# A change to a kernel

A Trainium2 kernel in raw Bass for eight cores. Each change is traced through the code before it is run; then its result is given, and at the end why.

## The inputs

From the reference program:

~~~python
D_MODEL = 1024
BATCH = 1
SEQ = 512
DEPTH = 2
N_MIXERS = 2
HEAD_DIM = 64
N_HEADS = D_MODEL // HEAD_DIM
DILATED_GROUPS = ((128, 1), (512, 4), (2048, 16))
N_GROUPS = len(DILATED_GROUPS)
ROPE_THETA = 500000.0
ROPE_DIM = HEAD_DIM // 4
BLK = 64
CONV_WIDTH = 3
FFN_HIDDEN = -(-8 * D_MODEL // (3 * 256)) * 256
NORM_EPS = 1e-6
NEG_INF = -1e30
kernel_name = "hybrid_dilated_attn_shortconv_adaln_encoder"
_drawn_inputs = setup_inputs
def setup_inputs(seed: int = 0) -> dict:
    key = jax.random.key(seed)
    ks = jax.random.split(key, 16)
    D, F = D_MODEL, FFN_HIDDEN
    n_a = (DEPTH + N_MIXERS - 1) // N_MIXERS
    n_b = DEPTH // N_MIXERS
    nrm = lambda k, shape, fan: jax.random.normal(k, shape, jnp.float32) * (fan ** -0.5)
    return {
        "x": jax.random.normal(ks[0], (BATCH, SEQ, D), jnp.float32),
        "c": jax.random.normal(ks[1], (BATCH, D), jnp.float32),
        "attn_w_qkv": nrm(ks[2], (n_a, D, N_GROUPS * 3 * D), D),
        "attn_w_o": nrm(ks[3], (n_a, D, D), D),
        "conv_w_in": nrm(ks[4], (n_b, D, 3 * D), D),
        "conv_w": nrm(ks[5], (n_b, CONV_WIDTH, D), CONV_WIDTH),
        "conv_w_out": nrm(ks[6], (n_b, D, D), D),
        "ada_w": nrm(ks[7], (DEPTH, D, 6 * D), D),
        "ada_b": 0.02 * jax.random.normal(ks[8], (DEPTH, 6 * D), jnp.float32),
        "norm_mix_g": 1.0 + 0.02 * jax.random.normal(ks[9], (DEPTH, D), jnp.float32),
        "norm_ffn_g": 1.0 + 0.02 * jax.random.normal(ks[10], (DEPTH, D), jnp.float32),
        "ffn_w_in": nrm(ks[11], (DEPTH, D, 2 * F), D),
        "ffn_w_out": nrm(ks[12], (DEPTH, F, D), F),
        "final_g": 1.0 + 0.02 * jax.random.normal(ks[13], (D,), jnp.float32),
    }
def setup_inputs(seed=0):
    import zlib
    import numpy as np
    out = dict(_drawn_inputs(seed))
    spreads = {}
    factors = {'norm_ffn_g': 2.885, 'norm_mix_g': 3.16, 'final_g': 2.779}
    for name, (base, spread) in spreads.items():
        noise = np.random.default_rng([zlib.crc32(name.encode()), seed]).standard_normal(out[name].shape)
        drawn = base * np.exp(spread * noise) if base else spread * noise
        out[name] = __import__('jax').numpy.asarray(drawn.astype(out[name].dtype))
    for name, factor in factors.items():
        out[name] = (out[name] * factor).astype(out[name].dtype)
    return out
~~~

## The kernel

This version passes the check below. Parts that the changes do not touch are left out, as marked.

~~~python
from contextlib import ExitStack
import numpy as np
import concourse.bass as bass
from concourse import mybir
F32 = mybir.dt.float32
F32R = mybir.dt.float32r
ALU = mybir.AluOpType
ACT = mybir.ActivationFunctionType
AXIS = mybir.AxisListType
P = 128
CORES = 8
D = 1024
S = 512
KT = D // P
F = 2816
FT = F // P
DH = 64
HEADS = D // DH
GROUPS = 3
EPS = 1e-6
SCALE = DH ** -0.5
NEG = -1e30
OWN = S // CORES
T = OWN + 2
REACH = 64
DILATION = (1, 4, 16)
GROUP_ORDER = (1, 2, 0)
CLASSES = 4
PER = S // CLASSES
ROWS = P // CLASSES
FROM, NQ = 16, 17
TQ = CLASSES * NQ
W0 = CLASSES * 49
CHUNK0 = W0 // 2
LEFT = CLASSES * FROM + 1
NEAR = W0 // CLASSES
AS = slice(FROM, FROM + NQ)
KLEN = {1: S, 2: S, 0: W0}
KCOL = {1: 0, 2: S, 0: 2 * S}
KEYS = 2 * S + W0
SCOL = {1: 0, 2: PER, 0: 2 * PER}
SCORES = 2 * PER + W0
QUARTERS = 4
QF = D // QUARTERS
SLAB = KT * QF
HALF = D // 2
QHEADS = HEADS // QUARTERS
RING, MORE = 7, 13
HI = 2
ARING = 5
HEAD_SLOTS = (2, 3, 4, 5)
JOBS = 12
FIRST_JOBS = 2
JOB_VEC = (1, 0, 2, 3, 4, 5, 7, 6, 8, 9, 10, 11)
QUERIES = (("Q", 1), ("Q", 2), ("Q", 0))
VALUE_SLABS = (("V", 1), ("V", 2))
QUARTER_SLABS = (("Q", 1), ("K", 0), ("Q", 2), ("Q", 0), ("V", 0), ("K", 1), ("K", 2))
QUARTER_SLABS_LAST = (("Q", 1), ("K", 1), ("Q", 2), ("K", 0), ("Q", 0), ("K", 2))
TILES = (("Q", 1, 0), ("K", 0, 0), ("Q", 2, 0), ("K", 0, 1), ("Q", 0, 0), ("V", 0, 0),
         *(("K", g, part) for g in (1, 2) for part in (0, 1)))
TILES_LAST = (("Q", 1, 0), ("K", 1, 0), ("Q", 2, 0), ("K", 0, 0), ("Q", 0, 0), ("K", 2, 0),
              *(("K", g, 1) for g in (1, 0, 2)), ("V", 0, 0))
NT = len(TILES)
def qkv_stream():
    order = []
    for q in range(QUARTERS):
        last = q == QUARTERS - 1
        order += [(what, g, q) for what, g in (QUARTER_SLABS_LAST if last else QUARTER_SLABS)]
        if q:
            order += [(what, g, q - 1) for what, g in VALUE_SLABS]
        if last:
            order += [(what, g, q) for what, g in (("V", 0), *VALUE_SLABS)]
    return order
STREAM = qkv_stream()
SLAB_OF = {slab: n for n, slab in enumerate(STREAM)}
QKV_SLABS = len(STREAM)
ALL_TILES = TILES * (QUARTERS - 1) + TILES_LAST
QKV_TILES = len(ALL_TILES)
WO = QKV_SLABS
PAIRS = FT // 2
FFN0 = WO + QUARTERS
CONV_IN = FFN0 + 3 * PAIRS
CONV_OUT = CONV_IN + 3 * QUARTERS
FFN1 = CONV_OUT + QUARTERS
SLABS = FFN1 + 3 * PAIRS
FFNS = (FFN0, FFN1)
def ffn_order():
    order = []
    for t in range(PAIRS):
        order += [("gate", t), ("up", t)] + ([("down", t - 1)] if t else [])
    return order + [("down", PAIRS - 1)]
FFN_ORDER = ffn_order()
FFN_AT = {slab: i for i, slab in enumerate(FFN_ORDER)}
SPLIT_SLABS = (("K", 1), ("K", 2))
SPLITS = [n for n in range(QKV_SLABS) if STREAM[n][:2] in SPLIT_SLABS]
SPLIT_NO = {n: i for i, n in enumerate(SPLITS)}
COLUMN_BANKS = 4
DOWN_BANK = 4
NORM_BANK = 6
SBANK, PTBANK, XBANK, OBANK, QBANK = 2, 4, 5, 7, 7
YBANKS = (4, 5, 6)
SH1, SC1, G1, SH2, SC2, G2 = (KT * n for n in range(6))
L1 = 6 * KT
GATES = (G1, G2, L1 + G1, L1 + G2)
SHIFTS = (SH2, L1 + SH1, L1 + SH2)
SCALES = (SC1, SC2, L1 + SC1, L1 + SC2)
ALL_T, OWN_T = slice(0, T), slice(1, OWN + 1)
COLS = (ALL_T, ALL_T, OWN_T, OWN_T)
GROUPS_OF = (QUARTERS, 2, QUARTERS, 2)
BEFORE = (0, 4, 6, 10)
SLOT_CHUNKS = ((0, 0, 0, 0, 0, 2, 1, 1, 1, 1), *((1, 0, 1, 1, 2, 3, 4, 3, 4, 3),) * 2, (1, 0, 1, 3, 2, 3, 3, 3, 4, 0),
               (0, 3, 3, 2, 2))
CHUNKS = [divmod(c, KT) for c in range(JOBS * KT)]
CHUNK_SLOT = [slot for slot, n in enumerate(sum(SLOT_CHUNKS, ())) for _ in range(n)]
CHUNK_LEAD = 4
HEAD_CHUNKS = FIRST_JOBS * KT
SLAB_0_AFTER = HEAD_CHUNKS - 4
assert len(CHUNK_SLOT) + HEAD_CHUNKS == len(CHUNKS)
def tile_slab(j):
    what, g, _ = ALL_TILES[j]
    return SLAB_OF[what, g, j // NT]
def last_tile(n):
    if n >= QKV_SLABS:
        return QKV_TILES + n - QKV_SLABS + 1
    return max(j for j in range(QKV_TILES) if tile_slab(j) == n) + 1
def chunk_buffers():
    slots, before, uses, last, count = [], [], [], {}, {}
    for c in range(JOBS * KT):
        slot = c % (ARING + 2 * len(HEAD_SLOTS)) if c < HEAD_CHUNKS else (c - HEAD_CHUNKS) % ARING
        slots.append(slot)
        before.append(last.get(slot))
        last[slot] = c
        count[slot] = count.get(slot, 0) + 1
        uses.append(count[slot])
    return slots, before, uses
ADA_SLOT, ADA_BEFORE, ADA_USE = chunk_buffers()
def head_chunks(slot):
    own = [ARING + 2 * HEAD_SLOTS.index(slot) + i for i in range(2)]
    return max(c for c in range(HEAD_CHUNKS) if ADA_SLOT[c] in own) + 1
def mix_steps():
    steps = []
    for q in range(QUARTERS - 1):
        steps += [(q, slice(0, 4), k, slice(2 * rp, 2 * rp + 2)) for k in range(KT) for rp in (0, 1)]
    for heads in (slice(0, 2), slice(2, 4)):
        steps += [(QUARTERS - 1, heads, k, slice(0, CLASSES)) for k in range(KT)]
    return steps
MIXES = mix_steps()
MIXES_TO = [max(i for i, step in enumerate(MIXES) if step[0] == q) + 1 for q in range(QUARTERS)]
# ... lines 149 to 160 left out
        for i, slot in enumerate(s):
            at["S"].setdefault(base + slot, []).append(2 * q + i)
        for i, slot in enumerate(t):
            at["T"].setdefault(base + slot, []).append(QHEADS * q + i)
        for slot, n in mixes:
# ... lines 166 to 169 left out
AT = attention_slots()
SLOTS = max(AT["O"]) + 1
def release_time(n):
    if n >= QKV_SLABS:
        return SLOTS + n - QKV_SLABS + 1
    what, g, q = STREAM[n]
    if (what, g) in VALUE_SLABS:
        return min(slot for slot, quarters in AT["O"].items() if q in quarters) + 0.7
    return last_tile(n)
LAST_KEYS = QKV_TILES - 1
MORE_TIMES = (LAST_KEYS,) * 6 + (SLOTS - 1,) * 2 + (SLOTS - 0.3,) * 2 + (SLOTS,) * 3
assert len(MORE_TIMES) == MORE
def raw_buffers():
    free = {k: k - RING for k in range(RING)}
    free |= {RING + i: time for i, time in enumerate(MORE_TIMES)}
    slots, before, uses, times, last = [], [], [], [], {}
    for n in range(SLABS):
        slot = min(free, key=lambda k: (free[k], k))
        slots.append(slot)
        before.append(last.get(slot))
        uses.append(sum(k == slot for k in slots))
        times.append(free[slot])
        last[slot] = n
        free[slot] = release_time(n)
    return slots, before, uses, times
def hi_buffers():
    slots, before, last = {}, {}, {}
    for i, n in enumerate(SPLITS):
        slot = slots[n] = i % HI
        before[n] = last.get(slot)
        last[slot] = n
    return slots, before
RAW_SLOT, RAW_BEFORE, RAW_USE, RAW_TIME = raw_buffers()
HI_SLOT, HI_BEFORE = hi_buffers()
def chunk_time(c):
    before = ADA_BEFORE[c]
    free = CHUNK_SLOT[before - HEAD_CHUNKS] + 1 if before >= HEAD_CHUNKS else 0
    slot = CHUNK_SLOT[c - HEAD_CHUNKS]
    return max(free, slot - CHUNK_LEAD) - (0.5 if slot >= QKV_TILES else 0)
def chunks_before(n):
    return sum(chunk_time(c) < RAW_TIME[n] for c in range(HEAD_CHUNKS, len(CHUNKS)))
SPLIT_AHEAD = ((4, 6),) * (QUARTERS - 1) + ((-1, 3),)
HIGHS_AT = {NT * q + slot: [SPLITS[2 * q + i]] for q in range(QUARTERS) for i, slot in enumerate(SPLIT_AHEAD[q])}
AT["W"] = {QKV_TILES + 1: [WO, WO + 1], QKV_TILES + 2: [WO + 2], QKV_TILES + 3: [WO + 3]}
TURN_QUERIES = TILES.index((*QUERIES[-1], 0)) + 1
def encoder(nc, xT, xown, cb, wstream, adaw, adab, gains, convw, masks, rope, ident, edges, yout):
    with ExitStack() as ctx:
        at = [(nc.sbuf_base + 63) // 64 * 64]
        def sb(name, shape, dt=F32):
            t = nc.alloc_sbuf_tensor_at(name, shape, dt, offset=at[0])
            at[0] += (4 * int(np.prod(shape[1:])) + 63) // 64 * 64
            return t
        def sem(name):
            return ctx.enter_context(nc.semaphore(name))
        ring_at = at[0]
        raw1 = sb("w_raw", [P, RING, SLAB])
        whi1_at = at[0]
        whi1 = sb("w_hi", [P, HI, SLAB], F32R)
        h_at = at[0]
        hh = sb("h_hi", [P, KT, S], F32R)
        hl = sb("h_lo", [P, KT, S], F32R)
        tok_at = at[0]
        htok = sb("h_by_token", [P, CLASSES, D])
        near_at = at[0]
        hwin = sb("h_near", [P, KT, W0])
        k_at = at[0]
        K = sb("keys", [P, 2, KEYS])
        PT = sb("probs_t", [P, CLASSES, 2, QHEADS, NQ])
# ... lines 238 to 267 left out
        warm = sb("table_load", [1, 8])
        nmax = sb("neg_max", [P, 2])
        turn = sb("turn", [P, 2])
        den = sb("denom", [P, 2])
        rden = sb("denom_inv", [P, 2])
        assert at[0] <= nc.sbuf_usable_end, (at[0], nc.sbuf_usable_end)
        at[0] = ring_at
        wlo1 = sb("w_lo", [P, RING, SLAB], F32R)
        raw2 = []
        for i, a in enumerate((h_at, h_at + 4 * SLAB, h_at + 8 * SLAB, h_at + 12 * SLAB, whi1_at, whi1_at + 4 * SLAB,
                               tok_at, tok_at + 4 * SLAB, y_at, y_at + 4 * SLAB,
                               ada_at, ada_at + 4 * SLAB, ada_at + 8 * SLAB)):
            at[0] = a
            raw2.append(sb(f"w_raw_more{i}", [P, SLAB]))
        assert y_at + 8 * SLAB <= rope_at and ada_at + 12 * SLAB <= y_at
        at[0] = y_at
        xall = sb("x_all", [P, KT, S])
        assert at[0] <= rope_at
        at[0] = tok_at
# ... lines 287 to 308 left out
        ps = ctx.enter_context(nc.psum_tensor("ps", [P, 8, 512], F32))
        flat = ps[:, :, :].rearrange("p b n -> p (b n)")
        raw_in = [sem(f"raw_in{i}") for i in range(RING + MORE)]
# ... lines 312 to 332 left out
        hi_ready = sem("hi_ready")
        lo_ready = sem("lo_ready")
        tile_done = sem("tile_done")
# ... lines 336 to 344 left out
        y_done = sem("y_done")
        y_ready = sem("y_ready")
        pv_done = sem("pv_done")
# ... lines 348 to 369 left out
        for j, (what, g, part) in enumerate(ALL_TILES):
            q = j // NT
            if what == "Q":
                bank_of[j] = QBANK
            else:
                bank_of[j] = len(uses) % 2
                bank_read[j] = uses[-2] if len(uses) >= 2 else None
            if what == "K" or (what, g) == QUERIES[-1]:
                rotation[j] = len(rotation) + 1
            if what == "K":
                uses.append((qk_read, rotation[j]))
            elif what == "V":
                uses.append((v_ready, q + 1))
        QK_QUARTER = 1 + 2 * GROUPS
        def keys_ready(pair):
            q, half_ = divmod(pair, 2)
            return max(rotation[j] for j in range(q * NT, q * NT + NT) if ALL_TILES[j][::2] == ("K", half_))
        def hi(n, cols):
            return whi1[:, HI_SLOT[n], cols]
        def lo(n, cols):
            return wlo1[:, RAW_SLOT[n], cols]
        def raw(n, cols):
            i = RAW_SLOT[n]
            return raw1[:, i, cols] if i < RING else raw2[i - RING][:, cols]
        def ada(c):
            i = ADA_SLOT[c]
            if i < ARING:
                return aring[:, i, :]
            slot, a = divmod(i - ARING, 2)
            return raw1[:, HEAD_SLOTS[slot], a * D:a * D + D]
        def by_class(t, m):
            return t.rearrange("p (r m) -> p r m", m=m)
        def split(n):
            return n in SPLIT_NO
        def half(i):
            return slice(DH * i, DH * i + DH)
        def group(i, g):
            n = KT // GROUPS_OF[i]
            return range(n * g, n * g + n)
        def column_bank(n, first):
            return (n - first) % COLUMN_BANKS
        def ffn_slab(layer, what, t):
            return FFNS[layer] + FFN_AT[what, t]
        def ffn_bank(what, t):
            return (2 * t + (what == "up")) % COLUMN_BANKS
        ALL = slice(0, SLAB)
        FREED = ((tile_done, LAST_KEYS),) * 6 + ((y_done, len(MIXES)),) * 2 + ((pv_done, QUARTERS),) * 2 + (
            (mod_ready, JOBS * KT),) * 3
        block = ctx.enter_context(nc.Block())
        @block.sync
        def _(sp):
            def load_slab(n):
                slot = RAW_SLOT[n]
                before = RAW_BEFORE[n]
                if before is not None and (before >= QKV_SLABS or STREAM[before][:2] not in VALUE_SLABS):
                    sp.wait_ge(tile_done, last_tile(before))
                elif before is not None:
                    sp.wait_ge(pv_done, STREAM[before][2] + 1)
                elif slot in HEAD_SLOTS:
                    sp.wait_ge(mod_ready, head_chunks(slot))
                elif slot >= RING:
                    sp.wait_ge(*FREED[slot - RING])
                sp.dma_start(raw(n, ALL), wstream[n]).then_inc(raw_in[slot], 16)
            def load_chunk(c):
                if ADA_BEFORE[c] is not None:
                    sp.wait_ge(mod_ready, ADA_BEFORE[c] + 1)
                sp.dma_start(ada(c), adaw[CHUNKS[c]]).then_inc(ada_in[ADA_SLOT[c]], 16)
            sp.dma_start(cond[:, :], cb).then_inc(small_in, 16)
            sp.dma_start(bias[:, :], adab).then_inc(small_in, 16)
            sp.dma_start(gain[:, :], gains).then_inc(small_in, 16)
            sp.dma_start(idn[:, :], ident).then_inc(ident_in, 16)
            for i in range(4):
                sp.dma_start(xall[:, 2 * i:2 * i + 2, :], xT[:, 2 * i:2 * i + 2, :]).then_inc(x_in[i], 16)
            for c in range(HEAD_CHUNKS):
                if c == SLAB_0_AFTER:
                    load_slab(0)
                load_chunk(c)
            load_slab(1)
            for dst, src in ((cosT, rope[0]), (sinT, rope[1]), (mask, masks), (cw, convw), (edge, edges)):
                sp.dma_start(dst[:, :], src).then_inc(tables_in, 16)
            c = HEAD_CHUNKS
            for n in range(2, SLABS):
                while c < HEAD_CHUNKS + chunks_before(n):
                    load_chunk(c)
                    c += 1
                load_slab(n)
                if n == WO + 1:
                    sp.wait_ge(qk_ready, QUARTERS * QK_QUARTER)
                    sp.dma_start(x[:, :, :], xown).then_inc(xown_in, 16)
            for i in range(2):
                sp.wait_ge(fin_ready, i + 1)
                sp.dma_start(yout[:, 4 * i:4 * i + 4, :], h[:, 4 * i:4 * i + 4, OWN_T]).then_inc(out_done, 16)
            sp.wait_ge(out_done, 32)
        @block.scalar
        def _(act):
            highs_done = [0]
            def highs(upto):
                for n in range(highs_done[0], upto + 1):
                    highs_done[0] = n + 1
                    if not split(n):
                        continue
                    if HI_BEFORE[n] is not None:
                        act.wait_ge(tile_done, last_tile(HI_BEFORE[n]))
                    act.wait_ge(raw_in[RAW_SLOT[n]], 16 * RAW_USE[n])
                    nc.scalar.copy(hi(n, ALL), raw(n, ALL)).then_inc(hi_ready, 1)
            act.wait_ge(small_in, 48)
            nc.scalar.activation(cond[:, :], cond[:, :], ACT.Silu).then_inc(cond_ready, 1)
            for k in range(KT):
                act.wait_ge(x_in[k // 2], 16)
                nc.scalar.activation(sqall[:, k, :], xall[:, k, :], ACT.Square).then_inc(sqall_ready, 1)
            act.wait_ge(setup, 1)
            act.wait_ge(ssqall_ready, 1)
            nc.scalar.activation(stdall[:, 0, :], ps[:, NORM_BANK, :], ACT.Sqrt, bias=eps[:, 0:1],
                                 scale=1.0 / D).then_inc(stdall_ready, 1)
            act.wait_ge(gain_ready, 1)
            for k in range(KT):
# ... lines 486 to 488 left out
                nc.scalar.activation(by_class(hwin[:, k, :], NEAR), by_class(xall[:, k, :], PER)[:, :, 0:NEAR], ACT.Identity,
                                     bias=shift, scale=scale).then_inc(hwin_ready, 1)
                nc.scalar.activation(hh[:, k, :], xall[:, k, :], ACT.Identity, bias=shift, scale=scale).then_inc(hhi_ready, 1)
            def take_turned(k):
                act.wait_ge(xt_done, k + 1)
                nc.scalar.copy(htok[:, :, k * P:k * P + P],
                               ps[:, XBANK + k % 2, :].rearrange("p (r n) -> p r n", r=CLASSES)).then_inc(xt_ready, 1)
            def take_probs(hd):
                act.wait_ge(s_read, hd + 1)
                b = hd % 2
                nc.scalar.activation(probs[:, b, :], probs[:, b, :], ACT.Exp, bias=nmax[:, b:b + 1], scale=-1.0,
                                     accum_out=den[:, b:b + 1]).then_inc(exp_done, 1)
            def take_pt(hd):
                q, h = divmod(hd, QHEADS)
                act.wait_ge(pt_done, hd + 1)
                if h == 0 and q:
                    act.wait_ge(y_done, MIXES_TO[q - 1])
                    act.wait_ge(pv_done, q)
                bank = PTBANK + h % 2
                far = ps[:, bank, 0:2 * P].rearrange("p (g r n) -> p r g n", g=2, r=CLASSES)
                near = ps[0:CHUNK0, bank, 2 * P:4 * P].rearrange("p (c r n) -> p c r n", c=2, r=CLASSES)
                nc.scalar.copy(PT[:, :, :, h, :], far[:, :, :, 0:NQ]).then_inc(pt_ready, 1)
                nc.scalar.copy(PT0[:, h, :, :].rearrange("p c (r a) -> p c r a", r=CLASSES),
                               near[:, :, :, 0:NQ]).then_inc(pt_ready, 1)
            def take_mixed(i):
                q, heads, k, classes = MIXES[i]
                act.wait_ge(y_done, i + 1)
                if q:
                    act.wait_ge(pv_done, q)
                r, n = classes.stop - classes.start, heads.stop - heads.start
                src = ps[:, YBANKS[i % 3], 0:2 * r * n * NQ]
                dst = mixed[:, k, classes, :, :]
                if n < QHEADS:
                    src = src.rearrange("p (r g m) -> p r g m", r=r, g=2)
                    dst = dst.rearrange("p r (g h) a -> p r g (h a)", g=2)[:, :, :, heads.start * NQ:heads.stop * NQ]
                else:
                    dst = dst.rearrange("p r m a -> p (r m a)")
                nc.scalar.copy(dst, src).then_inc(y_ready, 1)
            def take_o(q):
                act.wait_ge(pv_done, q + 1)
                nc.scalar.copy(o_all[:, 2 * q:2 * q + 2, :].rearrange("p i (a r) -> p i r a", r=CLASSES),
                               ps[:, OBANK, 0:2 * TQ].rearrange("p (i r a) -> p i r a", i=2, r=CLASSES)).then_inc(o_ready, 1)
            for j in range(SLOTS):
                for q in AT["O"].get(j, ()):
                    take_o(q)
                for hd in AT["T"].get(j, ()):
                    take_pt(hd)
                mixes = AT["Y"].get(j, ())
                for pair in AT["S"].get(j, ()):
                    take_probs(2 * pair)
                    for i in mixes[:1]:
                        take_mixed(i)
                    mixes = mixes[1:]
                    take_probs(2 * pair + 1)
                for i in mixes:
                    take_mixed(i)
                for k in AT["X"].get(j, ()):
                    take_turned(k)
                for n in HIGHS_AT.get(j, ()):
                    highs(n)
                if j < QKV_TILES and ALL_TILES[j][0] == "V":
                    q = j // NT
                    act.wait_ge(tile_done, j + 1)
                    if q >= 2:
                        act.wait_ge(pv_done, q - 1)
                    nc.scalar.copy(V0[:, q % 2, :, :],
                                   ps[0:CHUNK0, bank_of[j], :].rearrange("p (a n) -> p a n", a=2)).then_inc(v_ready, 1)
            warmed = [0]
            def load_table(function):
                nc.scalar.activation(warm[:, warmed[0]:warmed[0] + 1], eps[0:1, 0:1], function)
                warmed[0] += 1
            def square(i):
                for g in range(GROUPS_OF[i]):
                    act.wait_ge(x_upd, BEFORE[i] + g + 1)
                    ks = slice(group(i, g).start, group(i, g).stop)
                    nc.scalar.activation(squares[:, ks, COLS[i]], x[:, ks, COLS[i]], ACT.Square).then_inc(sq_ready, 1)
                act.wait_ge(ssq_ready, i + 1)
                nc.scalar.activation(std[:, COLS[i]], ps[:, NORM_BANK, COLS[i]], ACT.Sqrt, bias=eps[:, 0:1],
                                     scale=1.0 / D).then_inc(std_ready, 1)
            def gates(layer):
                for i in range(PAIRS):
                    c = layer * PAIRS + i
                    act.wait_ge(tile_done, last_tile(ffn_slab(layer, "gate", i)))
                    if c >= 2:
                        act.wait_ge(hid_ready, c - 1)
# ... lines 574 to 579 left out
                act.wait_ge(down_half, layer + 1)
                nc.scalar.copy(tok[rows, 0, :], ps[rows, DOWN_BANK, :]).then_inc(tok_act, 1)
            load_table(ACT.Sqrt)
            square(0)
# ... lines 584 to 587 left out
            for i in range(QUARTERS):
                n = CONV_IN + 3 * i
                act.wait_ge(tile_done, last_tile(n))
                if i >= 2:
                    act.wait_ge(cu_ready, i - 1)
                nc.scalar.copy(ctok[:, i % 2, :, :], ps[:, column_bank(n, CONV_IN), 0:2 * T].rearrange(
                    "p (a m) -> p a m", a=2)).then_inc(c_ready, 1)
                act.wait_ge(tile_done, last_tile(n + 2))
                if i >= 2:
                    act.wait_ge(b_turned, i - 1)
                nc.scalar.copy(btok[:, i % 2, :], ps[:, column_bank(n + 2, CONV_IN), 0:QF]).then_inc(b_copied, 1)
            for i in range(QUARTERS):
                n = CONV_OUT + i
                act.wait_ge(tile_done, last_tile(n))
                act.wait_ge(b_turned, QUARTERS + i - 1)
                nc.scalar.copy(btok[:, i % 2, :], ps[:, column_bank(n, CONV_OUT), 0:QF]).then_inc(b_copied, 1)
            square(2)
            load_table(ACT.Silu)
            gates(1)
            load_table(ACT.Sqrt)
            square(3)
        @block.vector
        def _(dve):
            links, lows_done = [0], [0]
            def link(ins):
                links[0] += 1
                ins.then_inc(link_dve, 1)
                dve.wait_ge(link_dve, links[0])
            def lows(upto):
                for n in range(lows_done[0], upto + 1):
                    lows_done[0] = n + 1
                    if not split(n):
                        continue
                    dve.wait_ge(hi_ready, SPLIT_NO[n] + 1)
                    nc.vector.tensor_tensor(lo(n, ALL), raw(n, ALL), hi(n, ALL).bitcast(F32),
                                            ALU.subtract).then_inc(lo_ready, 1)
            def chunk(c):
                job, k = CHUNKS[c]
                dve.wait_ge(ada_in[ADA_SLOT[c]], 16 * ADA_USE[c])
                m = KT * JOB_VEC[job] + k
                nc.vector.tensor_tensor_reduce(ada(c), ada(c), cond[:, :], 1.0, bias[:, m:m + 1], ALU.mult, ALU.add,
                                               modv[:, m:m + 1]).then_inc(mod_ready, 1)
            def mod_gain(i, vec):
                g = slice(KT * i, KT * i + KT)
                dve.wait_ge(mod_ready, KT * JOB_VEC.index(vec // KT) + KT)
                nc.vector.scalar_tensor_tensor(out=aff[:, g], in0=modv[:, vec:vec + KT], scalar=1.0, in1=gain[:, g],
                                               op0=ALU.add, op1=ALU.mult).then_inc(gain_ready, 1)
                dve.wait_ge(gain_ready, i + 1)
# ... lines 636 to 651 left out
            for k in range(KT):
# ... lines 653 to 657 left out
                nc.vector.tensor_tensor(hl[:, k, :], xall[:, k, :], hh[:, k, :].bitcast(F32),
                                        ALU.subtract).then_inc(hlo_dve, 1)
            swap = [(r + 8) % 16 if r < 16 else r for r in range(32)]
            def rotate(j):
                count = rotation[j]
                what, g, part = ALL_TILES[j]
                dve.wait_ge(tile_done, j + 1)
                n = KLEN[g] if what == "K" else 2 * GROUPS * TQ
                src, a, b = ps[:, bank_of[j], 0:n], ropeA[:, 0:n], ropeB[:, 0:n]
# ... lines 667 to 683 left out
            def masked(hd):
                b = hd % 2
                dve.wait_ge(s_done, hd // 2 + 1)
                if hd >= 2:
                    dve.wait_ge(pt_done, hd - 1)
                nc.vector.memset(turn[:, b:b + 1], 0.0)
                nc.vector.tensor_tensor_reduce(probs[:, b, :], ps[:, SBANK + b, 0:SCORES], mask[:, :], -SCALE, 3e38,
                                               ALU.add, ALU.min, nmax[:, b:b + 1]).then_inc(s_read, 1)
            def normalise(hd):
                b = hd % 2
                dve.wait_ge(exp_done, hd + 1)
                link(nc.vector.reciprocal(rden[:, b:b + 1], den[:, b:b + 1]))
                nc.vector.tensor_scalar(probs[:, b, :], probs[:, b, :], rden[:, b:b + 1], None,
                                        ALU.mult).then_inc(prob_ready, 1)
            dve.wait_ge(tables_in, 5 * 16)
            for j in range(SLOTS):
                chunks = [HEAD_CHUNKS + i for i, slot in enumerate(CHUNK_SLOT) if slot == j]
                for pair in AT["S"].get(j, ()):
                    masked(2 * pair)
                    masked(2 * pair + 1)
                    for c in chunks[:1]:
                        chunk(c)
                    chunks = chunks[1:]
                    normalise(2 * pair)
                    normalise(2 * pair + 1)
                for n in HIGHS_AT.get(j, ()):
                    lows(n)
                for c in chunks:
                    chunk(c)
                if j < QKV_TILES:
                    if j % NT == TURN_QUERIES:
                        rotate(j - 1)
                    if j in rotation and ALL_TILES[j][0] == "K":
                        rotate(j)
            def by_k(t, first, k, m):
                return t[:, first + k.start:first + k.stop].unsqueeze(2).broadcast_to([P, k.stop - k.start, m])
            def residual(i, g, bank, first=0):
                cols = COLS[i]
                m = cols.stop - cols.start
                for c, k in enumerate(group(i, g)):
                    last = nc.vector.scalar_tensor_tensor(out=x[:, k, cols], in0=ps[:, bank, first + c * m:first + c * m + m],
                                                          scalar=modv[:, GATES[i] + k:GATES[i] + k + 1],
                                                          in1=x[:, k, cols], op0=ALU.mult, op1=ALU.add)
                last.then_inc(x_upd, 1)
# ... lines 728 to 746 left out
            def gated(layer):
                cols = COLS[1 + 2 * layer]
                m = cols.stop - cols.start
                for i in range(PAIRS):
                    c = layer * PAIRS + i
                    dve.wait_ge(tile_done, last_tile(ffn_slab(layer, "up", i)))
                    dve.wait_ge(gate_ready, c + 1)
                    nc.vector.tensor_tensor(hid[:, 2 * i:2 * i + 2, cols], gate[:, c % 2, :, cols],
                                            ps[:, ffn_bank("up", i), 0:2 * m].rearrange("p (a m) -> p a m", a=2),
                                            ALU.mult).then_inc(hid_ready, 1)
            def down(layer):
                rows = slice(0, P if layer else T)
                dve.wait_ge(tile_done, last_tile(ffn_slab(layer, "down", PAIRS - 1)))
                nc.vector.tensor_copy(tok[rows, 1, :], ps[rows, DOWN_BANK + 1, :]).then_inc(tok_dve, 1)
                for g in range(2):
                    dve.wait_ge(turned, 2 * layer + g + 1)
                    residual(1 + 2 * layer, g, g)
# ... lines 764 to 769 left out
            for g in range(QUARTERS):
                dve.wait_ge(tile_done, last_tile(WO + g))
                residual(0, g, column_bank(WO + g, WO))
            norm(0)
# ... lines 774 to 776 left out
            for i in range(QUARTERS):
                n, b = CONV_IN + 3 * i, i % 2
                dve.wait_ge(tile_done, last_tile(n + 1))
                dve.wait_ge(c_ready, i + 1)
                nc.vector.tensor_tensor(cu[:, b, :, :], ctok[:, b, :, :], ps[:, column_bank(n + 1, CONV_IN), 0:2 * T].rearrange(
# ... lines 782 to 800 left out
                dve.wait_ge(b_turned, QUARTERS + g + 1)
                residual(2, g, column_bank(CONV_OUT + g, CONV_OUT), QF)
            norm(2)
            gated(1)
            down(1)
            norm(3)
        @block.tensor
        def _(pe):
            def weights(n):
                if split(n):
                    pe.wait_ge(lo_ready, SPLIT_NO[n] + 1)
                else:
                    pe.wait_ge(raw_in[RAW_SLOT[n]], 16 * RAW_USE[n])
            def turn_tokens(k):
                pe.wait_ge(hall_ready, k + 1)
                if k >= 2:
                    pe.wait_ge(xt_ready, k - 1)
                for r in range(CLASSES):
                    last = nc.tensor.transpose(ps[:, XBANK + k % 2, r * P:r * P + P], xall[:, k, r * P:r * P + P],
                                               idn[:, :])
                last.then_inc(xt_done, 1)
            def scores(pair):
                q, part = divmod(pair, 2)
                pe.wait_ge(qk_ready, keys_ready(pair))
                pe.wait_ge(zeroed, 1)
                if pair:
                    pe.wait_ge(s_read, 2 * pair)
                for i, g in enumerate(GROUP_ORDER):
                    n = PER if g else W0
                    for r in range(CLASSES):
# ... lines 831 to 836 left out
            def mixed_before(hd):
                at = min(slot for slot, heads in AT["T"].items() if hd in heads)
                return sum(len(steps) for slot, steps in AT["Y"].items() if slot < at)
            def transpose(hd):
                b = hd % 2
                pe.wait_ge(prob_ready, hd + 1)
                if hd >= 2:
                    pe.wait_ge(pt_ready, 2 * (hd - 1))
                if mixed_before(hd):
                    pe.wait_ge(y_ready, mixed_before(hd))
                for i in range(4):
                    n, col = (P, i * P) if i < 2 else (CHUNK0, 2 * P + (i - 2) * CHUNK0)
                    last = nc.tensor.transpose(ps[0:n, PTBANK + b, i * P:i * P + P], probs[:, b, col:col + n], idn[:, :])
                last.then_inc(pt_done, 1)
            def mix(i):
# ... lines 852 to 856 left out
                for r in range(classes.start, classes.stop):
# ... lines 858 to 865 left out
                    else:
                        last = nc.tensor.matmul(ps[:, YBANKS[i % 3], to], htok[:, r, k * P:k * P + P], probs_of,
                                                start=True, stop=True)
                last.then_inc(y_done, 1)
            def values(q):
                pe.wait_ge(y_ready, MIXES_TO[q])
                pe.wait_ge(v_ready, q + 1)
                for pair in (0, 1):
# ... lines 874 to 883 left out
                    for c in (0, 1):
                        for b in (0, 1):
                            h = 2 * pair + b
                            last = nc.tensor.matmul(ps[half(b), OBANK, pair * TQ:pair * TQ + TQ],
                                                    V0[:, q % 2, c, h * DH:h * DH + DH], PT0[:, h, c, :],
                                                    start=False, stop=(c == 1))
                last.then_inc(pv_done, 1)
            def three(out_, a_hi, a_lo, b_hi, b_lo, first, stop):
                nc.tensor.matmul(out_, a_hi, b_hi, start=first, stop=False)
                nc.tensor.matmul(out_, a_lo, b_hi, start=False, stop=False)
                return nc.tensor.matmul(out_, a_hi, b_lo, start=False, stop=stop)
            def tile(j):
                what, g, part = ALL_TILES[j]
                q, n, bank = j // NT, tile_slab(j), bank_of[j]
                if (what, g) == QUERIES[0] and q:
                    pe.wait_ge(qk_read, rotation[(q - 1) * NT + TURN_QUERIES - 1])
                    if q >= 2:
                        pe.wait_ge(o_ready, q - 1)
                if what != "Q" and bank_read[j] is not None:
                    pe.wait_ge(*bank_read[j])
                weights(n)
                if what == "Q":
                    for pair in (0, 1):
                        i = 2 * GROUP_ORDER.index(g) + pair
                        for k in range(KT):
                            if j == 0:
                                pe.wait_ge(hwin_ready, k + 1)
                            for b in (0, 1):
                                w = slice(k * QF + pair * P + b * DH, k * QF + pair * P + b * DH + DH)
                                last = nc.tensor.matmul(ps[half(b), bank, i * TQ:i * TQ + TQ], raw(n, w),
                                                        by_class(hwin[:, k, :], NEAR)[:, :, AS], start=(k == 0), stop=(k == KT - 1))
                elif what == "V":
                    for a in (0, 1):
                        for k in range(KT):
                            w = slice(k * QF, k * QF + QF)
                            t = slice(a * CHUNK0, a * CHUNK0 + CHUNK0)
                            last = nc.tensor.matmul(ps[0:CHUNK0, bank, a * QF:a * QF + QF], hwin[:, k, t], raw(n, w),
                                                    start=(k == 0), stop=(k == KT - 1))
                else:
                    for k in range(KT):
                        w = slice(k * QF + part * P, k * QF + part * P + P)
                        if g:
                            if j < NT:
                                pe.wait_ge(hlo_dve, k + 1)
                            last = three(ps[:, bank, :], hi(n, w), lo(n, w), hh[:, k, :], hl[:, k, :],
                                         k == 0, k == KT - 1)
                        else:
                            last = nc.tensor.matmul(ps[:, bank, 0:W0], raw(n, w), hwin[:, k, :], start=(k == 0),
                                                    stop=(k == KT - 1))
                last.then_inc(tile_done, 1)
            def clear(bank, n):
                for b in (0, 1):
                    nc.tensor.matmul(ps[half(b), bank, 0:n], zeros[:, :], cosT[:, 0:n], start=True, stop=False)
            def output(n, ks):
                bank = column_bank(n, WO)
                weights(n)
                if ks.start == 0:
                    clear(bank, 2 * T)
                for blk in (0, 1):
                    for k in ks:
                        for b in (0, 1):
                            w = slice(k * QF + blk * P + b * DH, k * QF + blk * P + b * DH + DH)
                            last = nc.tensor.matmul(ps[half(b), bank, blk * T:blk * T + T], raw(n, w), o_all[:, k, ALL_T],
                                                    start=False, stop=(blk == 1 and k == KT - 1))
                return last
# ... lines 949 to 956 left out
            for j in range(SLOTS):
# ... lines 958 to 963 left out
                for n in AT["W"].get(j, ()):
                    if n - WO < 2:
                        pe.wait_ge(*uses[n - WO - 2])
                    pe.wait_ge(o_ready, QUARTERS - 1)
                    output(n, range(KT - 2))
# ... lines 969 to 972 left out
                if j < QKV_TILES:
                    tile(j)
            def column(n, src, cols, bank, ready=None, per=1, read=None):
                weights(n)
                if read is not None:
                    pe.wait_ge(*read)
                m = cols.stop - cols.start
                for blk in (0, 1):
                    for k in range(KT):
                        if blk == 0 and ready is not None and k % per == 0:
                            pe.wait_ge(ready[0], ready[1] + k // per + 1)
                        for b in (0, 1):
                            w = slice(k * QF + blk * P + b * DH, k * QF + blk * P + b * DH + DH)
                            last = nc.tensor.matmul(ps[half(b), bank, blk * m:blk * m + m], raw(n, w), src[:, k, cols],
                                                    start=(k == 0), stop=(k == KT - 1))
                last.then_inc(tile_done, 1)
            def square_sums(i, g):
                pe.wait_ge(sq_ready, BEFORE[i] + g + 1)
                for k in group(i, g):
                    for b in (0, 1):
                        last = nc.tensor.matmul(ps[half(b), NORM_BANK, COLS[i]], ones[:, :], squares[:, k, COLS[i]],
                                                start=(k == 0), stop=(k == KT - 1))
                if g == GROUPS_OF[i] - 1:
                    last.then_inc(ssq_ready, 1)
            def turn(rows, src, to):
                if rows.stop == P:
                    return nc.tensor.matmul(to, src, fold[:, :], start=True, stop=True)
                return nc.tensor.transpose(to, src, idn[rows, rows])
            def down(layer, t):
# ... lines 1002 to 1005 left out
                for g in range(2):
# ... lines 1007 to 1012 left out
                    if t == PAIRS - 1 and g == 0:
                        last.then_inc(down_half, 1)
                last.then_inc(tile_done, 1)
            def ffn(layer):
                cols = COLS[1 + 2 * layer]
# ... lines 1018 to 1035 left out
            for i in range(QUARTERS):
                pe.wait_ge(o_ready, QUARTERS)
                output(WO + i, range(KT - 2, KT)).then_inc(tile_done, 1)
            for g in range(QUARTERS):
                square_sums(0, g)
            ffn(0)
            def conv_read(j):
                if j < COLUMN_BANKS:
                    return None
                before, its = divmod(j - COLUMN_BANKS, 3)
                return (c_ready, cu_ready, y_made)[its], before + 1
            def by_token(n, src, bank, read, ready=False):
                weights(n)
                pe.wait_ge(*read) if read else None
                for k in range(KT):
                    if ready and k % 2 == 0:
                        pe.wait_ge(y_made, k // 2 + 1)
                    last = nc.tensor.matmul(ps[half(k % 2), bank, 0:QF], src[:, k, :], raw(n, slice(k * QF, k * QF + QF)),
                                            start=k < 2, stop=k >= KT - 2)
                last.then_inc(tile_done, 1)
            def turn_b(i, bank):
                pe.wait_ge(b_copied, i + 1)
                for a in (0, 1):
                    c = QF + a * OWN
                    last = turn(slice(0, P), btok[:, i % 2, a * P:a * P + P], ps[:, bank, c:c + OWN])
                last.then_inc(b_turned, 1)
# ... lines 1062 to 1081 left out
def core_tokens(core):
    return (OWN * core - LEFT + np.arange(S)) % S
# ... lines 1084 to 1103 left out
        for part, sign in ((0, -1), (half, 1)):
# ... lines 1105 to 1110 left out
def column_slabs(w):
    n = w.shape[1] // QF
    return w.reshape(KT, P, n, QF).transpose(2, 1, 0, 3).reshape(n, P, SLAB)
# ... lines 1114 to 1116 left out
    for what, g, q in STREAM:
        out.append(column_slabs(qkv[:, g, "QKV".index(what), q * QF:q * QF + QF]))
    out.append(column_slabs(wo))
    def ffn(w_in, w_out):
        slabs = {"gate": column_slabs(w_in[:, :F]), "up": column_slabs(w_in[:, F:]),
                 "down": w_out.reshape(PAIRS, 2, P, D).transpose(0, 2, 1, 3).reshape(PAIRS, P, SLAB)}
        out.append(np.stack([slabs[what][t] for what, t in FFN_ORDER]))
# ... lines 1124 to 1131 left out
def feature_major(v):
    return np.ascontiguousarray(v.reshape(-1, P).T)
def kernel(x, c, attn_w_qkv, attn_w_o, conv_w_in, conv_w, conv_w_out, ada_w, ada_b, norm_mix_g, norm_ffn_g,
# ... lines 1135 to 1162 left out
    args = [nc.dram_tensor(k, v.shape, mybir.dt.from_np(v.dtype), kind="ExternalInput").ap()
            for k, v in maps[0].items()]
    args.append(nc.dram_tensor("y", (P, KT, OWN), F32, kind="ExternalOutput").ap())
# ... lines 1166 to 1169 left out
~~~

## The check

Each version is built for the chip and then run in the instruction-level simulator with its race detector on. The run must end, and the outputs must be finite and agree with the reference within bounds. A version can fail by a data race, a semaphore race, a deadlock, NaN or inf, wrong values, a read of memory that it has not written, or a refusal by the build. The simulator fills memory that was never written with NaN and refuses most reads of bytes that still belong to an earlier tile. The race detector takes semaphore waits and drains, with what follows from them, as order. Queue order serves between TensorE's matmuls and transposes, except in the row-tile case below; on another engine it does not order a compute instruction's write after an earlier compute instruction's read, whatever the distance. It also counts as data races, when nothing orders them, two engines on one PSUM bank and 32-partition quadrant, reads included; two matmuls from different row tiles of one tiling mode into one bank and quadrant; and two Pool instructions in which different Q7 cores both read or both write the same 16 partitions, the cores being counted from each operand's start partition. A wait on an engine's compute instruction covers its earlier compute instructions. Most reads of SBUF or PSUM bytes last written under another tensor's name are refused, padding included.

## Change 1, to the kernel above

~~~diff
--- before.py
+++ after.py
@@ -45,7 +45,7 @@
 SLAB = KT * QF
 HALF = D // 2
 QHEADS = HEADS // QUARTERS
-RING, MORE = 7, 13
+RING, MORE = 8, 12
 HI = 2
 ARING = 5
 HEAD_SLOTS = (2, 3, 4, 5)
@@ -92,8 +92,8 @@
 FFN_ORDER = ffn_order()
 FFN_AT = {slab: i for i, slab in enumerate(FFN_ORDER)}
 SPLIT_SLABS = (("K", 1), ("K", 2))
-SPLITS = [n for n in range(QKV_SLABS) if STREAM[n][:2] in SPLIT_SLABS]
-SPLIT_NO = {n: i for i, n in enumerate(SPLITS)}
+SPLITS = [j for j, (what, g, _) in enumerate(ALL_TILES) if (what, g) in SPLIT_SLABS]
+SPLIT_NO = {j: i for i, j in enumerate(SPLITS)}
 COLUMN_BANKS = 4
 DOWN_BANK = 4
 NORM_BANK = 6
@@ -177,7 +177,7 @@
         return min(slot for slot, quarters in AT["O"].items() if q in quarters) + 0.7
     return last_tile(n)
 LAST_KEYS = QKV_TILES - 1
-MORE_TIMES = (LAST_KEYS,) * 6 + (SLOTS - 1,) * 2 + (SLOTS - 0.3,) * 2 + (SLOTS,) * 3
+MORE_TIMES = (LAST_KEYS,) * 5 + (SLOTS - 1,) * 2 + (SLOTS - 0.3,) * 2 + (SLOTS,) * 3
 assert len(MORE_TIMES) == MORE
 def raw_buffers():
     free = {k: k - RING for k in range(RING)}
@@ -192,15 +192,7 @@
         last[slot] = n
         free[slot] = release_time(n)
     return slots, before, uses, times
-def hi_buffers():
-    slots, before, last = {}, {}, {}
-    for i, n in enumerate(SPLITS):
-        slot = slots[n] = i % HI
-        before[n] = last.get(slot)
-        last[slot] = n
-    return slots, before
 RAW_SLOT, RAW_BEFORE, RAW_USE, RAW_TIME = raw_buffers()
-HI_SLOT, HI_BEFORE = hi_buffers()
 def chunk_time(c):
     before = ADA_BEFORE[c]
     free = CHUNK_SLOT[before - HEAD_CHUNKS] + 1 if before >= HEAD_CHUNKS else 0
@@ -208,8 +200,8 @@
     return max(free, slot - CHUNK_LEAD) - (0.5 if slot >= QKV_TILES else 0)
 def chunks_before(n):
     return sum(chunk_time(c) < RAW_TIME[n] for c in range(HEAD_CHUNKS, len(CHUNKS)))
-SPLIT_AHEAD = ((4, 6),) * (QUARTERS - 1) + ((-1, 3),)
-HIGHS_AT = {NT * q + slot: [SPLITS[2 * q + i]] for q in range(QUARTERS) for i, slot in enumerate(SPLIT_AHEAD[q])}
+SPLIT_AHEAD = ((4, 5, 7, 8),) * (QUARTERS - 1) + ((-1, 3, 4, 6),)
+HIGHS_AT = {NT * q + slot: SPLITS[4 * q + i] for q in range(QUARTERS) for i, slot in enumerate(SPLIT_AHEAD[q])}
 AT["W"] = {QKV_TILES + 1: [WO, WO + 1], QKV_TILES + 2: [WO + 2], QKV_TILES + 3: [WO + 3]}
 TURN_QUERIES = TILES.index((*QUERIES[-1], 0)) + 1
 def encoder(nc, xT, xown, cb, wstream, adaw, adab, gains, convw, masks, rope, ident, edges, yout):
@@ -224,7 +216,7 @@
         ring_at = at[0]
         raw1 = sb("w_raw", [P, RING, SLAB])
         whi1_at = at[0]
-        whi1 = sb("w_hi", [P, HI, SLAB], F32R)
+        whi1 = sb("w_hi", [P, HI, SLAB // 2], F32R)
         h_at = at[0]
         hh = sb("h_hi", [P, KT, S], F32R)
         hl = sb("h_lo", [P, KT, S], F32R)
@@ -274,7 +266,7 @@
         at[0] = ring_at
         wlo1 = sb("w_lo", [P, RING, SLAB], F32R)
         raw2 = []
-        for i, a in enumerate((h_at, h_at + 4 * SLAB, h_at + 8 * SLAB, h_at + 12 * SLAB, whi1_at, whi1_at + 4 * SLAB,
+        for i, a in enumerate((h_at, h_at + 4 * SLAB, h_at + 8 * SLAB, h_at + 12 * SLAB, whi1_at,
                                tok_at, tok_at + 4 * SLAB, y_at, y_at + 4 * SLAB,
                                ada_at, ada_at + 4 * SLAB, ada_at + 8 * SLAB)):
             at[0] = a
@@ -384,10 +376,14 @@
         def keys_ready(pair):
             q, half_ = divmod(pair, 2)
             return max(rotation[j] for j in range(q * NT, q * NT + NT) if ALL_TILES[j][::2] == ("K", half_))
-        def hi(n, cols):
-            return whi1[:, HI_SLOT[n], cols]
-        def lo(n, cols):
-            return wlo1[:, RAW_SLOT[n], cols]
+        def part_of(t, part):
+            return t.rearrange("p (k f) -> p k f", k=KT)[:, :, part * P:part * P + P]
+        def hi(j):
+            return whi1[:, SPLIT_NO[j] % HI, :].rearrange("p (k f) -> p k f", k=KT)
+        def lo(j):
+            return part_of(wlo1[:, RAW_SLOT[tile_slab(j)], :], ALL_TILES[j][2])
+        def unsplit(j):
+            return part_of(raw1[:, RAW_SLOT[tile_slab(j)], :], ALL_TILES[j][2])
         def raw(n, cols):
             i = RAW_SLOT[n]
             return raw1[:, i, cols] if i < RING else raw2[i - RING][:, cols]
@@ -399,8 +395,6 @@
             return raw1[:, HEAD_SLOTS[slot], a * D:a * D + D]
         def by_class(t, m):
             return t.rearrange("p (r m) -> p r m", m=m)
-        def split(n):
-            return n in SPLIT_NO
         def half(i):
             return slice(DH * i, DH * i + DH)
         def group(i, g):
@@ -413,7 +407,7 @@
         def ffn_bank(what, t):
             return (2 * t + (what == "up")) % COLUMN_BANKS
         ALL = slice(0, SLAB)
-        FREED = ((tile_done, LAST_KEYS),) * 6 + ((y_done, len(MIXES)),) * 2 + ((pv_done, QUARTERS),) * 2 + (
+        FREED = ((tile_done, LAST_KEYS),) * 5 + ((y_done, len(MIXES)),) * 2 + ((pv_done, QUARTERS),) * 2 + (
             (mod_ready, JOBS * KT),) * 3
         block = ctx.enter_context(nc.Block())
         @block.sync
@@ -453,7 +447,7 @@
                     load_chunk(c)
                     c += 1
                 load_slab(n)
-                if n == WO + 1:
+                if n == FFN0 + 1:
                     sp.wait_ge(qk_ready, QUARTERS * QK_QUARTER)
                     sp.dma_start(x[:, :, :], xown).then_inc(xown_in, 16)
             for i in range(2):
@@ -462,16 +456,12 @@
             sp.wait_ge(out_done, 32)
         @block.scalar
         def _(act):
-            highs_done = [0]
-            def highs(upto):
-                for n in range(highs_done[0], upto + 1):
-                    highs_done[0] = n + 1
-                    if not split(n):
-                        continue
-                    if HI_BEFORE[n] is not None:
-                        act.wait_ge(tile_done, last_tile(HI_BEFORE[n]))
-                    act.wait_ge(raw_in[RAW_SLOT[n]], 16 * RAW_USE[n])
-                    nc.scalar.copy(hi(n, ALL), raw(n, ALL)).then_inc(hi_ready, 1)
+            def high(j):
+                i, n = SPLIT_NO[j], tile_slab(j)
+                if i >= HI:
+                    act.wait_ge(tile_done, SPLITS[i - HI] + 1)
+                act.wait_ge(raw_in[RAW_SLOT[n]], 16 * RAW_USE[n])
+                nc.scalar.copy(hi(j), unsplit(j)).then_inc(hi_ready, 1)
             act.wait_ge(small_in, 48)
             nc.scalar.activation(cond[:, :], cond[:, :], ACT.Silu).then_inc(cond_ready, 1)
             for k in range(KT):
@@ -544,8 +534,8 @@
                     take_mixed(i)
                 for k in AT["X"].get(j, ()):
                     take_turned(k)
-                for n in HIGHS_AT.get(j, ()):
-                    highs(n)
+                if j in HIGHS_AT:
+                    high(HIGHS_AT[j])
                 if j < QKV_TILES and ALL_TILES[j][0] == "V":
                     q = j // NT
                     act.wait_ge(tile_done, j + 1)
@@ -608,19 +598,14 @@
             square(3)
         @block.vector
         def _(dve):
-            links, lows_done = [0], [0]
+            links = [0]
             def link(ins):
                 links[0] += 1
                 ins.then_inc(link_dve, 1)
                 dve.wait_ge(link_dve, links[0])
-            def lows(upto):
-                for n in range(lows_done[0], upto + 1):
-                    lows_done[0] = n + 1
-                    if not split(n):
-                        continue
-                    dve.wait_ge(hi_ready, SPLIT_NO[n] + 1)
-                    nc.vector.tensor_tensor(lo(n, ALL), raw(n, ALL), hi(n, ALL).bitcast(F32),
-                                            ALU.subtract).then_inc(lo_ready, 1)
+            def low(j):
+                dve.wait_ge(hi_ready, SPLIT_NO[j] + 1)
+                nc.vector.tensor_tensor(lo(j), unsplit(j), hi(j).bitcast(F32), ALU.subtract).then_inc(lo_ready, 1)
             def chunk(c):
                 job, k = CHUNKS[c]
                 dve.wait_ge(ada_in[ADA_SLOT[c]], 16 * ADA_USE[c])
@@ -706,8 +691,8 @@
                     chunks = chunks[1:]
                     normalise(2 * pair)
                     normalise(2 * pair + 1)
-                for n in HIGHS_AT.get(j, ()):
-                    lows(n)
+                if j in HIGHS_AT:
+                    low(HIGHS_AT[j])
                 for c in chunks:
                     chunk(c)
                 if j < QKV_TILES:
@@ -807,10 +792,7 @@
         @block.tensor
         def _(pe):
             def weights(n):
-                if split(n):
-                    pe.wait_ge(lo_ready, SPLIT_NO[n] + 1)
-                else:
-                    pe.wait_ge(raw_in[RAW_SLOT[n]], 16 * RAW_USE[n])
+                pe.wait_ge(raw_in[RAW_SLOT[n]], 16 * RAW_USE[n])
             def turn_tokens(k):
                 pe.wait_ge(hall_ready, k + 1)
                 if k >= 2:
@@ -901,7 +883,10 @@
                         pe.wait_ge(o_ready, q - 1)
                 if what != "Q" and bank_read[j] is not None:
                     pe.wait_ge(*bank_read[j])
-                weights(n)
+                if j in SPLIT_NO:
+                    pe.wait_ge(lo_ready, SPLIT_NO[j] + 1)
+                else:
+                    weights(n)
                 if what == "Q":
                     for pair in (0, 1):
                         i = 2 * GROUP_ORDER.index(g) + pair
@@ -925,7 +910,7 @@
                         if g:
                             if j < NT:
                                 pe.wait_ge(hlo_dve, k + 1)
-                            last = three(ps[:, bank, :], hi(n, w), lo(n, w), hh[:, k, :], hl[:, k, :],
+                            last = three(ps[:, bank, :], hi(j)[:, k, :], lo(j)[:, k, :], hh[:, k, :], hl[:, k, :],
                                          k == 0, k == KT - 1)
                         else:
                             last = nc.tensor.matmul(ps[:, bank, 0:W0], raw(n, w), hwin[:, k, :], start=(k == 0),
~~~

### Trace

1. The diff, in order.
 - `RING, MORE = 8, 12`: ring slots 0..7, extra slots 8..19, still 20 `raw_in` semaphores.
 - `SPLITS`/`SPLIT_NO` index tiles instead of slabs.
 - `MORE_TIMES` and `FREED` have five `LAST_KEYS` entries instead of six.
 - `hi_buffers`, `HI_SLOT`, `HI_BEFORE`, `split`, `highs` and `lows` are removed.
 - `SPLIT_AHEAD`/`HIGHS_AT` hold four entries a quarter, each an integer.
 - `whi1` becomes [P, 2, 1024]; `raw2` loses one address at `whi1_at + 4 * SLAB`.
 - `part_of`, `hi(j)`, `lo(j)`, `unsplit(j)` are new, as are `high(j)` (ACT) and `low(j)` (DVE).
 - The `xown` load moves from after slab 37 to after slab 41 (`FFN0 + 1`).
 - `weights` always waits on `raw_in`; `tile` waits on `lo_ready` for split tiles.

2. Space. SLAB = 8·256 = 2048 words = 8192 B. `w_raw` grows 57344 to 65536 B and `w_hi` shrinks 16384 to 8192 B. The sum is 73728 B before and after, so `h_at` and everything behind it keep their addresses. The `raw2` addresses number 4+1+2+2+3 = 12 = MORE, and `MORE_TIMES` and `FREED` each give 5+2+2+3 = 12. The extra buffer at `whi1_at` needs 8192 B, exactly `w_hi`. Overlays in the unprinted allocation lines cannot be checked.

3. The split tiles by hand. NT = 10. In quarters 0..2 the K1/K2 tiles sit at 6, 7, 8, 9 (+10q). In `TILES_LAST` they sit at 1, 5, 6, 8, hence 31, 35, 36, 38. `SPLITS` has 16 entries. `HIGHS_AT`: 4→6, 5→7, 7→8, 8→9; 14→16, 15→17, 17→18, 18→19; 24, 25, 27, 28→26..29; then 29→31, 33→35, 34→36, 36→38. No key collides, and every key is below its tile.

4. Shapes. `hi(j)` views 1024 words as [P, 8, 128]. `part_of` cuts [P, 8, 256] to [P, 8, 128] at `part*P`. The old slice `k*QF + part*P` names the same words as `lo(j)[:, k, :]`. Copy and subtract have equal shapes, all in SBUF and starting at partition 0, so no VectorE two-quadrant input arises. Each matmul stationary operand is [128, 128] with unit step.

5. Does splitting half a slab damage the other half? `low(6)` overwrites part 0 in place under the name `w_lo`. `high(7)` and `low(7)` read `unsplit(7)`, part 1, last written by the DMA under `w_raw`. The word sets are disjoint: columns 0..127 and 128..255 of each 256. In the last quarter `high(36)` reads part 1 of slab 26 after tile 31 used part 0; the slab is released only at `last_tile(26)` = 37. Closed: `sp.wait_ge(tile_done, last_tile(before))` covers both parts. `low(7)` may write while PE reads part 0 for tile 6, but the bytes differ.

6. Reuse of the hi halves. `if i >= HI: act.wait_ge(tile_done, SPLITS[i - HI] + 1)`. For tile 8, i = 2: waits for 7, so tile 6 is complete. For tile 16, i = 4: waits for 9. For 31, i = 12: 29. For 38, i = 15: 36, tile 35. Tile `SPLITS[i-2]` itself waited on `lo_ready`, so the DVE read of that half is ordered too.

7. Removed waits. The K tile's direct wait was `lo_ready` and remains, now numbered per tile. ACT keeps `raw_in`; DVE gets it through `hi_ready`. Increments occur in `SPLITS` order on one engine each, counts 1..16, so no wait can be met by another increment. K tiles of group 0 still use `weights`. Split slabs must be in ring slots because `unsplit` indexes `raw1`; that is step 8.

8. Run of `raw_buffers`. Slabs 0..7 take slots 0..7. Slab 8 takes slot 0 (time 1), 9 slot 2 (3), 10 slot 1 (4), 11 slot 3 (5), 12 slot 4 (6), 13 slot 5 (8), 14 slot 6 (10), 15 slot 7 (11), 16 slot 2 (13). Times for the V1/V2 slabs depend on `attention_slots`, partly unseen. Slab 30, the last split, has an extra ring slot compared with before and its high is still at slot 33 as before, so its load is not later. Extra slots start at 39, above any ring time that slab 30 plausibly sees. Slot 7's first load aliases no head chunk, since `HEAD_SLOTS` is 2..5.

9. Does the new timing deadlock ACT, DVE and PE? Slot 7: ACT `high(8)` waits for tile 6; DVE runs `low(8)` before `rotate(7)`. Slot 8: `high(9)` waits for tile 7, whose low was done at slot 5, and `low(9)` follows `rotate(7)`. PE tile 9 comes after. Slot 29: `high(31)` waits for tile 28, whose low came at slot 27; `low(31)` precedes `rotate(29)`. Slot 33: `high(35)` waits for tile 29. Slot 36: `high(38)` waits for tile 35, whose low was at 33. Every wait of `high` for a tile points to an earlier slot.

10. Moved `xown`. SP blocks on `qk_ready` ≥ 28, which includes `rotate(38)`. Ahead of it on DVE stand the chunks of slots up to 38. The fourth chunk of slot 38 follows a slot-37 chunk by five, so its time is 38. It is issued only before a slab with `RAW_TIME` > 38. Releases at or below 38 number at most 32 (slabs 0..29 plus 31 and 32); with eight initial slots, slabs 0..39 at most have time ≤ 38. Slab 41 is therefore later than 38, and the chunk is issued before the block. Had the load stayed after slab 37, time 38 would not exceed 38: the move closes that cycle.

11. Can slabs 38..41 depend on `x`? Time 39 offers slab 30's slot and five extra slots, so they wait at most for tile 38, not for an output tile. Readers of `x` come after the output tiles; their `xown_in` wait is in unprinted lines, and the semaphore is unchanged. Bytes under `x` are freed by the same `qk_ready` wait, so loading later adds no hazard.

12. Other chunk and slab cycles. A slab of time t waits for tile t-1, which needs DVE work of slots up to t-1. Those chunks have times ≤ t-1 (at most four chunks share a slot against five buffers), so they are issued first. V slabs have time O + 0.7, above chunks of slot O. The last chunk, slot 44, has time 43 − 0.5 = 42.5, issued before the late slabs.

13. Does loading `whi1` as an extra slab race? `FREED` gives `tile_done` ≥ 39, so tile 38 is complete, and it is the last reader of either half. `low(38)` precedes it through `lo_ready`, and tile 36 precedes it in matmul order.

14. Weighing. No certain fault appears. Values are unchanged because each word gets the same hi/lo split. The riskiest new access is the in-place `low(j)` on half a slab while the other half is raw or being read, closed by disjoint columns and `last_tile`; next is the SP block at slab 41, closed by its time above 38. The remaining risk lies in unprinted overlays and attention slots. The forecast is a pass.

Verdict before the run: it passes the check (chance of passing: 83 in 100).

### Result

The version passed the check. It also gave the right result on a Trainium2 chip.

## Why change 1 passed

A near version deadlocked:

~~~text
DeadlockException: Deadlock detected!
simulate(): machine quiescent with 13 timeline(s) still parked — deadlock:
  Core 0: DVE waits for SP, SP waits for DVE.
  Core 0: DVE is stuck at I-1705 (CustomDveAnt, kernel.py:613): ada_in4 (Sem124) is 224 and must be >= 240. SP I-364 (DMACopy, kernel.py:430) would add 16, but comes 1 instruction after I-362, where SP is stuck; 2 more instructions would add to it.
  Core 0: SP is stuck at I-362 (DMACopy, kernel.py:452): qk_ready (Sem160) is 27 and must be >= 28. DVE I-1713 (TensorTensor, kernel.py:667) would add 1, but comes 5 instructions after I-1705, where DVE is stuck.
[cut]
~~~

From that version to this one:

~~~diff
--- before.py
+++ after.py
@@ -448,5 +448,5 @@
                     c += 1
                 load_slab(n)
-                if n == WO + 1:
+                if n == FFN0 + 1:
                     sp.wait_ge(qk_ready, QUARTERS * QK_QUARTER)
                     sp.dma_start(x[:, :, :], xown).then_inc(xown_in, 16)
~~~

The easiest place to break is the in-order SP stream, where `sp.wait_ge(qk_ready, QUARTERS * QK_QUARTER)` (28) blocks every later load. DVE can supply the last `qk_ready` increment only after its slot-38 chunks, the last of which is the 70th after the head. That chunk uses ada slot 4 for the fifteenth time, so it needs 240, exactly the count in the message. Its buffer predecessor sits in slot 37, so `chunk_time` gives 38, and `chunks_before(n)` reaches it only for a slab timed after 38.

The near version blocked at `if n == WO + 1:`, after slab 37. The chunk's DMA came behind that block: `ada_in4` stayed at 224, `qk_ready` at 27, and SP and DVE waited on each other. So slab 37 was timed at or below 38, with the ring now at eight slots: a time above 38 would have put the chunk's load ahead of the block. Its exact time rests partly on the unprinted `attention_slots`.

`if n == FFN0 + 1:` blocks after slab 41. At most 32 slabs are released by time 38; with eight initial slots only slabs 0 to 39 can be timed that early. All slot-38 chunks are therefore issued first. The rule comes from the code (one blocking wait in program order), and the message confirms the pair.

The trace in hindsight. The forecast was right. Step 10 decided it: it named the SP block, the fourth slot-38 chunk with time 38, and the bound of 32 releases plus eight slots, and it said that leaving the load after slab 37 would close a cycle. The message shows that cycle. The recounts hold: 28 increments of `qk_ready`, `WO` 36, `FFN0` 40, the last slot-44 chunk at 42.5, and 73728 B before and after. Steps 2, 8, 11 and 14 left doubts resting on unprinted overlays, value-slab times and the `xown_in` wait; the pass settles these for this version.

To carry over. When a ring gains a slot and so shifts which loads an in-order DMA queue issues early, recount which loads still stand behind each long wait on that queue, and check that the engine which must satisfy the wait does not need one of them first.
